# A change to a kernel

A Trainium2 kernel in Tile. Each change is traced through the code before it is run; then its result is given, and at the end why.

## The inputs

From the reference program:

~~~python
D_MODEL = 2048
BATCH = 1
SEQ = 512
DEPTH = 1
HEAD_DIM = 128
N_HEADS = D_MODEL // HEAD_DIM
N_HEADS_A = N_HEADS // 2
N_HEADS_B = N_HEADS - N_HEADS_A
WIDTH_A = N_HEADS_A * HEAD_DIM
WIDTH_B = N_HEADS_B * HEAD_DIM
DIL_CONFIGS = ((128, 1), (512, 4), (2048, 16))
DIL_BLOCK = 128
NSA_KV_GROUPS = 2
NSA_HPG = N_HEADS_B // NSA_KV_GROUPS
KV_WIDTH_B = NSA_KV_GROUPS * HEAD_DIM
CMP_BLOCK = 32
CMP_STRIDE = 16
CMP_HIDDEN = 2 * HEAD_DIM
SEL_BLOCK = 64
SEL_TOP_N = 16
SEL_FORCED_LOCAL = 2
SEL_Q_CHUNK = 64
FORCE_BONUS = 1.0e3
WIN_SIZE = 512
WIN_BLOCK = 128
N_GATES = 3
FFN_HIDDEN = -(-(8 * D_MODEL) // (3 * 256)) * 256
RMS_EPS = 1e-6
NEG_INF = -1e30
COL_SIZES = (WIDTH_A, WIDTH_A, WIDTH_A,
             WIDTH_B,
             KV_WIDTH_B, KV_WIDTH_B,
             KV_WIDTH_B, KV_WIDTH_B,
             KV_WIDTH_B, KV_WIDTH_B,
             N_HEADS_B * N_GATES)
P_IN = sum(COL_SIZES)
kernel_name = "hybrid_dilated_nsa_swiglu_block"
def setup_inputs(seed: int = 0) -> dict:
    key = jax.random.key(seed)
    ks = jax.random.split(key, 20)
    f32 = jnp.float32
    nrm = lambda k, shape, fan_in: jax.random.normal(k, shape, f32) * (fan_in ** -0.5)
    gain = lambda k, shape: 1.0 + 0.02 * jax.random.normal(k, shape, f32)
    return {
        "x": jax.random.normal(ks[0], (BATCH, SEQ, D_MODEL), f32),
        "norm1_g": gain(ks[1], (DEPTH, D_MODEL)),
        "w_in": nrm(ks[2], (DEPTH, D_MODEL, P_IN), D_MODEL),
        "cmp_pe_k": 0.1 * jax.random.normal(ks[3], (DEPTH, CMP_BLOCK, HEAD_DIM), f32),
        "cmp_w1_k": nrm(ks[4], (DEPTH, CMP_BLOCK * HEAD_DIM, CMP_HIDDEN), CMP_BLOCK * HEAD_DIM),
        "cmp_w2_k": nrm(ks[5], (DEPTH, CMP_HIDDEN, HEAD_DIM), CMP_HIDDEN),
        "cmp_pe_v": 0.1 * jax.random.normal(ks[6], (DEPTH, CMP_BLOCK, HEAD_DIM), f32),
        "cmp_w1_v": nrm(ks[7], (DEPTH, CMP_BLOCK * HEAD_DIM, CMP_HIDDEN), CMP_BLOCK * HEAD_DIM),
        "cmp_w2_v": nrm(ks[8], (DEPTH, CMP_HIDDEN, HEAD_DIM), CMP_HIDDEN),
        "grp_norm_a": gain(ks[9], (DEPTH, WIDTH_A)),
        "grp_norm_b": gain(ks[10], (DEPTH, WIDTH_B)),
        "w_out": nrm(ks[11], (DEPTH, WIDTH_A + WIDTH_B, D_MODEL), WIDTH_A + WIDTH_B),
        "norm2_g": gain(ks[12], (DEPTH, D_MODEL)),
        "w_gate": nrm(ks[13], (DEPTH, D_MODEL, FFN_HIDDEN), D_MODEL),
        "w_up": nrm(ks[14], (DEPTH, D_MODEL, FFN_HIDDEN), D_MODEL),
        "w_down": nrm(ks[15], (DEPTH, FFN_HIDDEN, D_MODEL), FFN_HIDDEN),
        "final_g": gain(ks[16], (D_MODEL,)),
    }
def setup_inputs(seed=0):
    import zlib
    import numpy as np
    out = dict(_drawn_inputs(seed))
    spreads = {}
    factors = {'norm1_g': 2.71,
     'cmp_pe_k': 8.0,
     'grp_norm_a': 15.389,
     'grp_norm_b': 15.802,
     'norm2_g': 5.2,
     'final_g': 8.433,
     'cmp_pe_v': 3.109}
    for name, (base, spread) in spreads.items():
        noise = np.random.default_rng([zlib.crc32(name.encode()), seed]).standard_normal(out[name].shape)
        drawn = base * np.exp(spread * noise) if base else spread * noise
        out[name] = __import__('jax').numpy.asarray(drawn.astype(out[name].dtype))
    for name, factor in factors.items():
        out[name] = (out[name] * factor).astype(out[name].dtype)
    return out
~~~

## The kernel

This version passes the check below. Parts that the changes do not touch are left out, as marked.

~~~python
import math
from collections import deque
from contextlib import ExitStack
import numpy as np
import concourse.bass as bass
import concourse.tile as tile
from concourse import mybir
from concourse._compat import with_exitstack
F32 = mybir.dt.float32
F32R = mybir.dt.float32r
AF = mybir.ActivationFunctionType
OP = mybir.AluOpType
S = 512
D = 2048
KB = D // 128
HD = 128
NH = 8
FF = 5632
FB = FF // 128
PH = 4
NPH = FB // PH
PASS2 = tuple(8 * b + a for a in range(8) for b in range(2))
EPS = 1e-6
BIG = 1e30
TWO = 1
AHEAD = (1, 2)
CLOSE = (1, 2, 3, 4)
OFF_QA, OFF_KA, OFF_VA, OFF_QB = 0, 1024, 2048, 3072
OFF_KC, OFF_VC, OFF_KS, OFF_VS, OFF_KW, OFF_VW, OFF_G = 4096, 4352, 4608, 4864, 5120, 5376, 5632
SM_G1, SM_G2, SM_GF, SM_GA, SM_GB, SM_PK, SM_PV = 0, 16, 32, 48, 56, 64, 96
NSM = 128
NCMP = 31
MH, ML, WH, WL = 32, 32, 16, 16
W1_AFTER = {"ks": (0, 0), "kw": (3, 3), "vs": (3, 3), "vw": (2, 2)}
def plan():
    p = [("c", u) for u in range(8)]
    n = 0
    for name in ("ks", "kw", "vs", "vw"):
        for half in range(2):
            p.append(("in", name, 0, half))
            for _ in range(W1_AFTER[name][half]):
                p.append(("w1", n))
                n += 1
    for j in range(NH):
        if j == 4:
            for name in ("ks", "kw", "vs", "vw"):
                for half in range(2):
                    p.append(("in", name, 1, half))
        for name in ("qb", "qa", "ka", "va"):
            for half in range(2):
                p.append(("in", name, j, half))
    for half in (1, 0):
        p += [("out", nb, half) for nb in (range(KB) if half else PASS2)]
    p += [("quad", f, q) for f in range(FB) for q in range(4)]
    return p
IN_OFF = {"ks": OFF_KS, "kw": OFF_KW, "vs": OFF_VS, "vw": OFF_VW, "qb": OFF_QB, "qa": OFF_QA,
          "ka": OFF_KA, "va": OFF_VA}
@with_exitstack
def block_kernel(ctx: ExitStack, tc: tile.TileContext, xt, wst, wdn, smalls, wg, w2c, bias, ident_in, out):
    nc = tc.nc
    ctx.enter_context(tc.manual_schedule())
    units = plan()
    pe, act, dve, pool_e, sp = nc.tensor, nc.scalar, nc.vector, nc.gpsimd, nc.sync
    base = ctx.enter_context(tc.tile_pool(name="base", bufs=1))
    wp = ctx.enter_context(tc.tile_pool(name="wp", bufs=1))
    ps = ctx.enter_context(tc.tile_pool(name="ps", bufs=1, space=bass.MemoryType.PSUM))
    def placed(pool, n, at, **kw):
        return pool.tile([128, n + 64], F32R, **kw)[:, at:at + n]
    sm = base.tile([128, NSM], F32, name="sm")
    ident = base.tile([128, 128], F32, name="ident")
    ones = base.tile([128, 128], F32, name="ones")
    slot = {x: base.tile([128, KB * S + 64], F32R, name="a" + x) for x in "hl"}
    ah = slot["h"][:, MH:MH + KB * S].rearrange("p (a b) -> p a b", b=S)
    al = slot["l"][:, ML:ML + KB * S].rearrange("p (a b) -> p a b", b=S)
    dve.memset(ones, 1.0)
    act.activation(ident[:, :1], ones[:, :1], AF.Copy)
    warm = ps.tile([128, 512], F32, tag="misc", name="warm")
    for _ in range(12):
        pe.matmul(warm[:, :128], ones, ones, start=True, stop=True)
    raws = {}
    state = {"dma": 0, "split": 0}
    LA = 4
    def load_to(n):
        while state["dma"] < min(n, len(units)):
            u = state["dma"]
            t = wp.tile([128, 1024], F32, tag="raw", name="raw", bufs=LA)
            for k in range(2 if u < TWO else 1):
                c = slice(512 * k, 512 * k + 512) if u < TWO else slice(0, 1024)
                sp.dma_start(t[:, c], wst[u][:, c])
            raws[u] = t
            state["dma"] += 1
    late = {}
    jobs = []
    todo_b = deque()
    lag = deque()
    def wsplit(even):
        return (placed(wp, 512, MH if even else WH, tag="wh", name="wh", bufs=5),
                placed(wp, 512, ML if even else WL, tag="wl", name="wl", bufs=5))
    class Job:
        def __init__(self, src, prep=None, post=None, load=None, dst=None, even=False):
            self.src, self.prep, self.post, self.load, self.dst, self.even = src, prep, post, load, dst, even
        def first(self):
            if self.load:
                self.load()
            if self.prep:
                self.prep()
            self.h, self.l = self.dst() if self.dst else wsplit(self.even)
            act.activation(self.h, self.src(), AF.Copy)
        def second(self):
            dve.tensor_tensor(self.l, self.src(), self.h.bitcast(F32), op=OP.subtract)
            if self.post:
                self.post()
    def half_of(u, k):
        return lambda: raws[u][:, 512 * k:512 * k + 512]
    for u, d in enumerate(units):
        if d[0] != "quad":
            for k in range(2):
                jobs.append(Job(half_of(u, k), load=lambda u=u: load_to(u + 1), even=True))
    n_plain = len(jobs)
    total = n_plain + 14 * FB + KB * NPH
    def split_to(n):
        while state["split"] < min(n + 1, len(jobs)):
            i = state["split"]
            jobs[i].first()
            if i:
                jobs[i - 1].second()
            state["split"] += 1
            if state["split"] == total:
                jobs[i].second()
    def mm3(o, wh, wl, mh, ml, start, stop):
        pe.matmul(o, wh, mh, start=start, stop=False)
        pe.matmul(o, wh, ml, start=False, stop=False)
        pe.matmul(o, wl, mh, start=False, stop=stop)
    pos = {"half": 0}
    side_hook = [lambda: None]
    def next_half():
        i = pos["half"]
        pos["half"] += 1
        split_to(i + (AHEAD[i] if i < len(AHEAD) else 3 if i < len(jobs) - KB - 1 else 4))
        if i < n_plain:
            load_to(i // 2 + LA)
        while lag and lag[0][0] <= i:
            lag.popleft()[1]()
        j = jobs[i]
        return j.h, j.l
    def later(n, f):
        i = len(lag)
        while i and lag[i - 1][0] > pos["half"] + n:
            i -= 1
        lag.insert(i, (pos["half"] + n, f))
    def flush():
        while lag:
            lag.popleft()[1]()
    def run_unit(subs):
        for k in range(0, len(subs), 4):
            h, l = next_half()
            for s in range(4):
                o, mh, ml, st, sp_ = subs[k + s]
                mm3(o, h[:, 128 * s:128 * s + 128], l[:, 128 * s:128 * s + 128], mh, ml, st, sp_)
                if s % 2:
                    side_hook[0]()
    class Rsqrt:
        def __init__(self, cols, width, eps=None):
            nt = len(cols)
            p = ps.tile([128, 512], F32, tag="misc", name="prs")
# ... lines 166 to 168 left out
            rs = base.tile([128, 8, 8], F32, tag="rs", name="rs", bufs=2)
# ... lines 170 to 179 left out
        def invert(self):
            dve.tensor_tensor(self.z, self.v, self.y, op=OP.mult)
            dve.tensor_scalar(self.v, self.v, EPS, None, op0=OP.mult)
    class Spread:
        def __init__(self, col):
            self.n = col.shape[-1]
            self.r = base.tile([128, 512], F32, tag="r", name="r", bufs=1)
            for t in range(self.n):
                dve.tensor_scalar(self.r[:, 128 * t:128 * t + 128], ident, col[:, t:t + 1], None, op0=OP.mult)
        def __call__(self, copy=True, tag="misc", bufs=1):
            pb = ps.tile([128, 512], F32, tag=tag, name="prb", bufs=bufs)
            for t in range(self.n):
                c = slice(128 * t, 128 * t + 128)
                pe.matmul(pb[:, c], ones, self.r[:, c], start=True, stop=True)
            if not copy:
                return pb
            act.activation(self.r[:, :128 * self.n], pb[:, :128 * self.n], AF.Copy)
            return self.r
    def tokens(*accs):
        return [[a[:, 128 * t:128 * t + 128] for a in accs] for t in range(accs[0].shape[-1] // 128)]
    def split_act(i, src, gain):
        act.activation(ah[:, i, :], src, AF.Copy, scale=gain)
        dve.scalar_tensor_tensor(al[:, i, :], src, gain, ah[:, i, :].bitcast(F32), op0=OP.mult,
                                 op1=OP.subtract)
    attn = ExitStack()
    ap_ = attn.enter_context(tc.tile_pool(name="attn", bufs=1))
    osb = ap_.tile([128, KB, S], F32, name="osb")
    gates = ap_.tile([128, 4, 32], F32, name="gates")[:, :, :24]
    kc = ap_.tile([128, 64], F32, name="kc")
    acc = ap_.tile([128, 2, S], F32, name="acc")
    cmp_ = ExitStack()
    cp = cmp_.enter_context(tc.tile_pool(name="cmp", bufs=1))
    kvs = cp.tile([128, 2, 2, 16, 2, 2, 32], F32R, name="kvs")
    wgt = cp.tile([128, KB, 24], F32, name="wgt")
    wgs = cp.tile([128, KB, 2, 24], F32R, name="wgs")
    w2 = osb[:, 0, :].rearrange("p (a b) -> p a b", a=4)
    hids = osb[:, 1, :].rearrange("p (s h) -> p s h", s=2)
    hidt = [osb[:, 2, :128].rearrange("p (a r b) -> p a r b", a=2, r=1),
            osb[:, 3, :384].rearrange("p (a g r b) -> p a g r b", a=2, g=2, r=3)]
    def tmp(name="tmp"):
        return ap_.tile([128, S], F32, tag="tmp", name=name, bufs=3)
    sp.dma_start(sm, smalls)
    xc = {}
    def load_x(k):
        t = tmp("xc")
        sp.dma_start(t, xt[k])
        xc[k] = t
# ... lines 227 to 229 left out
    pc = [ps.tile([128, 512], F32, tag=t, name="pc", bufs=2) for t in ("proj", "proj", "sc", "sc")]
    def square(k, x):
        t = acc[:, 0, :] if k == 0 else cp.tile([128, S], F32, tag="ku", name="xsq", bufs=2)
        act.activation(t, x, AF.Square)
        if k:
            dve.tensor_tensor(acc[:, 0, :], acc[:, 0, :], t, op=OP.add)
    for k in range(KB):
        x = xc.pop(k)
        split_act(k, x, sm[:, SM_G1 + k:SM_G1 + k + 1])
        later(0 if k < KB - 1 else -1, lambda k=k, x=x: square(k, x))
        if k + 2 < KB:
            load_x(k + 2)
# ... lines 242 to 251 left out
    pg = ps.tile([128, 512], F32, tag="o", name="pg")
# ... lines 253 to 259 left out
    def kv_low():
        if pend:
            l, u, h = pend.pop()
            dve.tensor_tensor(l, u, h.bitcast(F32), op=OP.subtract)
    def kv_part(s, g, v):
# ... lines 265 to 269 left out
        u = cp.tile([128, S], F32, tag="ku", name="ku", bufs=2)
        uv = u.rearrange("p (i c) -> p i c", i=16)
        n = 32 - v
        if v:
            pool_e.memset(uv[:, :, 31:], 0.0)
        dve.tensor_tensor(uv[:, :, :n], tv[:, :, v:], sm[:, c:c + 16, None].to_broadcast([128, 16, n]), op=OP.add)
        h, l = (kvs[:, s, v, :, i, g, :] for i in range(2))
        act.activation(h, uv, AF.Copy)
# ... lines 278 to 284 left out
    def task():
        (tasks.popleft() if tasks else kv_low)()
    side_hook[0] = task
    def gates_out():
        t = tmp()
        dve.tensor_tensor(t[:48, :], pg[:48, :], r1[:48, :], op=OP.mult)
        p = ps.tile([128, 4, 128], F32, tag="misc", name="pgt")
        for b in range(4):
            pe.transpose(p[:, b, :48], t[:48, 128 * b:128 * b + 128], ident[:48, :48])
        act.activation(gates, p[:, :, :24], AF.Copy)
        dve.tensor_tensor(gates, gates, p[:, :, 24:48], op=OP.add)
        act.activation(gates, gates, AF.Sigmoid)
    hid = {}
    def w1_unit(n):
        s, i = divmod(n, 8)
        if n == 0:
            hid[0] = ps.tile([128, 512], F32, tag="t", name="phid", bufs=2)
            hid[1] = ps.tile([128, 512], F32, tag="t", name="phid", bufs=2)
# ... lines 303 to 314 left out
    def compressed(s):
        pt = ps.tile([128, 512], F32, tag="misc", name="phidt")
# ... lines 317 to 330 left out
        p2 = ps.tile([128, 512], F32, tag="misc", name="pcmp")
# ... lines 332 to 344 left out
    def in_unit(p, half):
        run_unit([(p, ah[:, 8 * half + k, :], al[:, 8 * half + k, :], half == 0 and k == 0,
                   half == 1 and k == 7) for k in range(8)])
    def kvq(tag):
        return ap_ if tag[1] in "sw" else late["pool"]
    def evac(p, tag, scale=None, keep=False):
        t = tmp()
        if scale is None:
            dve.tensor_tensor(t, p, r1, op=OP.mult)
        else:
            dve.scalar_tensor_tensor(t, p, scale, r1, op0=OP.mult, op1=OP.mult)
        ph, pl = (MH, ML) if tag[0] == "k" else (WH, WL)
        h = placed(kvq(tag), S, ph, tag=tag + "h", name=tag + "h")
        l = placed(kvq(tag), S, pl, tag=tag + "l", name=tag + "l")
        act.activation(h, t, AF.Copy)
        dve.tensor_tensor(l, t, h.bitcast(F32), op=OP.subtract)
        return (h, l, t) if keep else (h, l)
    def evac_v(p):
        t = tmp()
        dve.tensor_tensor(t, p, r1, op=OP.mult)
        return t
    def v_turn(t, tag):
        p = ps.tile([128, 512], F32, tag="misc", name="pv")
        for b in range(4):
            pe.transpose(p[:, 128 * b:128 * b + 128], t[:, 128 * b:128 * b + 128], ident)
        h = placed(kvq(tag), S, WH, tag=tag + "h", name=tag + "h")
        l = placed(kvq(tag), S, WL, tag=tag + "l", name=tag + "l")
        act.activation(h, p, AF.Copy)
        dve.tensor_tensor(l, p, h.bitcast(F32), op=OP.subtract)
        return (h, l)
    SCALE = -1.0 / math.sqrt(HD)
    def load_bias(i):
        b = late["pool"].tile([128, 640], F32, tag="bias", name="bias", bufs=2)
        sp.dma_start(b, bias[i])
        return b
    class Att:
        def __init__(self, kind, q, k, v, bias_t, gate, o, first, last, done=None):
            self.kind, self.q, self.k, self.v, self.bias = kind, q, k, v, bias_t
            self.gate, self.o, self.first, self.last, self.done = gate, o, first, last, done
            self.e = {}
            self.s_steps = [self.cmp_s] if kind == "cmp" else [lambda: self.s([3]), lambda: self.s([2]),
                                                               lambda: self.s([1, 0])]
            self.t_steps = [self.cmp_t, self.cmp_pv] if kind == "cmp" else [
                lambda: self.t([3]), lambda: self.t([2]), lambda: self.t([1, 0]), self.pv]
        def scale_rows(self, e, den, t, guard):
            if guard:
                dve.tensor_scalar(den, den, 1e-30, None, op0=OP.max)
            dve.reciprocal(den, den)
            if self.gate is None:
                dve.tensor_scalar(e, e, den, None, op0=OP.mult)
            else:
                dve.tensor_scalar(e, e, den, gates[:, t, self.gate:self.gate + 1], op0=OP.mult, op1=OP.mult)
        def s(self, tiles):
            p = ps.tile([128, 512], F32, tag="sc", name="psc", bufs=2)
            e = late["pool"].tile([128, 128 * sum(t + 1 for t in tiles)], F32, tag=f"e{tiles[0]}", name="e")
            st = late["pool"].tile([128, 4], F32, tag="st", name="st", bufs=4)
# ... lines 401 to 421 left out
        def t(self, tiles):
            p = ps.tile([128, 512], F32, tag="t", name="pt", bufs=2)
# ... lines 424 to 437 left out
        def pv(self):
            vh, vl = self.v()
            if self.first:
                self.o["p"] = ps.tile([128, 512], F32, tag="o", name="po")
            p = self.o["p"]
            for b in range(4):
                q0 = min(b, 2)
                n = 4 - q0
                mh = et_h[:, 3 * b + q0:3 * b + 4, :]
                ml = et_l[:, 3 * b + q0:3 * b + 4, :]
                mm3(p[:, 128 * q0:512], vh[:, 128 * b:128 * b + 128], vl[:, 128 * b:128 * b + 128], mh, ml,
                    self.first and b == 0, self.last and b == 3)
            if self.last:
                self.done(p)
        def cmp_s(self):
            p = ps.tile([128, 512], F32, tag="sc", name="psc", bufs=2)
            e = late["pool"].tile([128, 4, 32], F32, tag="ec", name="ec")
            e3 = late["e3"]
            st = late["pool"].tile([128, 16], F32, tag="stc", name="stc", bufs=2)
            q = self.q[2]
            for t in range(4):
                pe.matmul(p[:, 32 * t:32 * t + 32], q[:, 128 * t:128 * t + 128], self.k, start=True, stop=True)
            for t in range(4):
                dve.tensor_tensor_reduce(e[:, t, :NCMP], p[:, 32 * t:32 * t + NCMP],
                                         self.bias[:, 512 + 32 * t:512 + 32 * t + NCMP], 1.0, 1e29, OP.add,
                                         OP.min, st[:, t:t + 1])
                act.activation(e[:, t, :NCMP], e[:, t, :NCMP], AF.Exp, bias=st[:, t:t + 1], scale=-1.0,
                               accum_out=st[:, 4 + t:5 + t])
            dve.tensor_scalar(st[:, 4:8], st[:, 4:8], 1e-30, None, op0=OP.max)
            dve.reciprocal(st[:, 4:8], st[:, 4:8])
            for t in range(4):
                dve.tensor_scalar(e3[:, t, :, :NCMP], e[:, t, None, :NCMP].to_broadcast([128, 3, NCMP]),
                                  st[:, 4 + t:5 + t], gates[:, t, self.gate:self.gate + 1],
                                  op0=OP.mult, op1=OP.mult)
        def cmp_t(self):
            p = ps.tile([128, 512], F32, tag="t", name="pt", bufs=2)
            for t in range(4):
                pe.transpose(p[:96, 128 * t:128 * t + 128], late["e3"][:, t, :, :], ident)
            src = p.rearrange("p (b q) -> p b q", q=128)
            act.activation(et_h[:96, 0:4, :], src[:96], AF.Copy)
            dve.tensor_tensor(et_h[64:96, 0:4, :], src[64:96], et_h[64:96, 0:4, :].bitcast(F32), op=OP.subtract)
        def cmp_pv(self):
            self.o["p"] = ps.tile([128, 512], F32, tag="o", name="po")
            pe.matmul(self.o["p"], self.v(), et_h[:96, 0:4, :], start=True, stop=False)
    queue = deque()
    now = [0]
    cur = {"s": None, "t": None, "ready": deque(), "turn": 0}
    SLACK = 2
    def step():
        now[0] += 1
        for _ in range(2):
            turn = cur["turn"]
            cur["turn"] ^= 1
            if turn == 0:
                if cur["t"] is None and cur["ready"] and cur["ready"][0][0] + SLACK < now[0]:
                    cur["t"] = cur["ready"].popleft()[1]
                    cur["ti"] = 0
                    cur["tat"] = -9
                a = cur["t"]
                if a is not None:
                    is_pv = cur["ti"] == len(a.t_steps) - 1
                    if is_pv and (cur["tat"] + SLACK > now[0] or (a.v is not None and not a.v.ready())):
                        continue
                    a.t_steps[cur["ti"]]()
                    cur["tat"] = now[0]
                    cur["ti"] += 1
                    if cur["ti"] == len(a.t_steps):
                        cur["t"] = None
                    return True
            else:
                if cur["s"] is None and queue and len(cur["ready"]) == 0:
                    if isinstance(queue[0], Att):
                        cur["s"] = queue.popleft()
                        cur["si"] = 0
                    else:
                        queue.popleft()()
                        return True
                a = cur["s"]
                if a is not None:
                    t = cur["t"]
                    if t is not None and t.kind != "cmp" and a.kind != "cmp" and cur["ti"] <= cur["si"]:
                        continue
                    a.s_steps[cur["si"]]()
                    cur["si"] += 1
                    if cur["si"] == len(a.s_steps):
                        cur["s"] = None
                        cur["ready"].append((now[0], a))
                    return True
        return False
    def idle():
        return not queue and cur["s"] is None and cur["t"] is None and not cur["ready"]
    class V:
        def __init__(self, x=None):
            self.x = x
        def ready(self):
            return self.x is not None
        def __call__(self):
            return self.x
    first_acc = {0: True, 1: True}
    def head_done(i, grp):
        def f(p):
            act.activation(osb[:, i, :], p, AF.Copy)
            a = acc[:, grp, :]
            if first_acc[grp]:
                act.activation(a, p, AF.Square)
                first_acc[grp] = False
            else:
                t = tmp("osq")
                act.activation(t, p, AF.Square)
                pool_e.tensor_tensor(a, a, t, op=OP.add)
        return f
    def proj_block(upto=None):
        return ps.tile([128, 512], F32, tag="proj", name="pp", bufs=2)
    kv = {}
    n1 = 0
    def kv_group(g, w1):
        nonlocal n1
        for name in ("ks", "kw", "vs", "vw"):
            p = proj_block()
            for half in range(2):
                in_unit(p, half)
                if w1:
                    if name == "ks" and half == 0:
                        gates_out()
                    if W1_AFTER[name][half]:
                        while tasks or pend:
                            task()
                    for _ in range(W1_AFTER[name][half]):
                        w1_unit(n1)
                        n1 += 1
                        if n1 in (10, 12):
                            next(comp[0], None)
            if name[0] == "k":
                kv[name] = evac(p, name)
            else:
                kv[name] = V()
                t = evac_v(p)
                queue.append(lambda t=t, name=name, v=kv[name]: setattr(v, "x", v_turn(t, name)))
    kv_group(0, True)
    cmp_.close()
    late["pool"] = attn.enter_context(tc.tile_pool(name="attn2", bufs=1))
    et_h = placed(late["pool"], 13 * 128, MH, name="et_h").rearrange("p (a b) -> p a b", b=128)
    et_l = placed(late["pool"], 13 * 128, ML, name="et_l").rearrange("p (a b) -> p a b", b=128)
    late["e3"] = late["pool"].tile([128, 4, 3, 32], F32, name="ecs")
    dve.memset(late["e3"], 0.0)
    dve.memset(et_h[:, 11, :].bitcast(F32), 0.0)
    dve.memset(et_l[:, 11, :].bitcast(F32), 0.0)
    for _ in range(2):
        queue.appendleft(lambda: next(comp[1], None))
    side_hook[0] = step
    for j in range(NH):
        if j == 4:
            kv_group(1, False)
        g = j // 4
        bb = load_bias(8 + j)
        ba = load_bias(j)
        p = proj_block()
        for half in range(2):
            in_unit(p, half)
        q = evac(p, "qb", SCALE, True)
        o = {}
        queue.append(Att("cmp", q, kc[:, 32 * g:32 * g + 32],
                         V(et_h[:96, 7 + 3 * g, :]), bb, 3 * j, o, True, False))
        queue.append(Att("sel", q, kv["ks"], kv["vs"], bb, 3 * j + 1, o, False, False))
        queue.append(Att("win", q, kv["kw"], kv["vw"], bb, 3 * j + 2, o, False, True, head_done(8 + j, 1)))
        p = proj_block()
        for half in range(2):
            in_unit(p, half)
        q = evac(p, "qa", SCALE)
        p = proj_block()
        for half in range(2):
            in_unit(p, half)
        k = evac(p, "ka")
        v = V()
        queue.append(Att("dil", q, k, v, ba, None, {}, True, True, head_done(j, 0)))
        p = proj_block()
        for half in range(2):
            in_unit(p, half)
            if j == NH - 1 and half == 0:
                for i in range(8):
                    later(i // 2, lambda i=i: split_act(i, osb[:, 8 + i, :], sm[:, SM_GB + i:SM_GB + i + 1]))
        t = evac_v(p)
        queue.append(lambda t=t, v=v: setattr(v, "x", v_turn(t, "va")))
    base_u = units.index(("quad", 0, 0))
    dn_loads = deque((p, nb) for p in range(NPH - 1) for nb in range(KB))
    dn = {}
    def load_dn():
        if dn_loads:
            k = dn_loads.popleft()
            dn[k] = wp.tile([128, 512], F32, tag="rawd", name="rawd", bufs=2)
            sp.dma_start(dn[k], wdn[k[0], k[1]])
    fin = []
    def load_fin(n):
        while len(fin) < min(n, KB // 2):
            k = 2 * len(fin)
            fin.append(wp.tile([128, 1024], F32, tag="raw", name="fin", bufs=LA))
            sp.dma_start(fin[-1].rearrange("p (n c) -> p n c", n=2), wdn[NPH - 1, k:k + 2].rearrange("n p c -> p n c"))
    def quad_jobs(f, order):
        u = base_u + 4 * f
        def q(i, k):
            return raws[u + i][:, 512 * k:512 * k + 512]
        def comb(o, a, b, op):
            return lambda: dve.tensor_tensor(o(), a(), b(), op=op)
        def nxt(i):
            return lambda: load_to(u + 4 + i + 1)
        r = {}
        for k in range(2):
            A11, A21, A22, A12 = (lambda i=i, k=k: q(i, k) for i in range(4))
            if f == 0:
                def s1(A11=A11, A21=A21, A22=A22):
                    comb(A11, A11, A21, OP.subtract)()
                    comb(A21, A21, A22, OP.add)()
                r["P1", k] = Job(A11, load=nxt(-1))
                r["P5", k] = Job(A21, prep=s1)
                r["P7", k] = Job(A11)
                r["P4", k] = Job(A22)
            else:
                r["P1", k] = Job(A11)
                r["P7", k] = Job(A11, prep=comb(A11, A11, A21, OP.subtract))
                r["P4", k] = Job(A22, post=comb(A21, A21, A22, OP.add))
                r["P5", k] = Job(A21)
            r["P6", k] = Job(A22, prep=comb(A22, A22, A11, OP.subtract))
            r["P2", k] = Job(A12)
            r["P3", k] = Job(A12, prep=comb(A12, A12, A22, OP.subtract))
        if f + 1 < FB:
            if f == 0:
                r["P6", 1].post = nxt(1)
                r["P3", 1].post = nxt(3)
            else:
                r["P6", 1].post = nxt(0)
                r["P5", 1].post = nxt(1)
                r["P3", 1].post = nxt(3)
        else:
            r["P6", 1].post = lambda: load_fin(1)
            r["P5", 1].post = lambda: load_fin(2)
            r["P3", 1].post = lambda: load_fin(LA)
        r["P1", 0].even = f in (1, 2) or f % 8 == 5
        return [r[p, k] for p in order for k in range(2)]
    ORDER0 = ("P1", "P5", "P2", "P7", "P4", "P6", "P3")
    ORDER = ("P1", "P7", "P4", "P6", "P5", "P2", "P3")
    def dn_job(p, nb):
        return Job(lambda: dn[p, nb], post=load_dn)
    def kept(nb):
        def f():
            t, n = ("", nb) if nb < 8 else ("B11" if nb < 12 else "T1", nb % 4)
            return tuple(slot[t + x][:, at + 512 * n:at + 512 * n + 512] for x, at in (("h", WH), ("l", WL)))
        return f
    sched = []
    for f in range(FB):
        qj = quad_jobs(f, ORDER if f else ORDER0)
        p = f // PH - 1
        nb = 0
        for i, name in enumerate(ORDER if f else ORDER0):
            sched.append(("q", f, name))
            jobs += qj[2 * i:2 * i + 2]
            if f and f % PH == 0 and i:
                for _ in range(3 if i < 5 else 4):
                    if nb < KB:
                        sched.append(("d", p, nb))
                        jobs.append(dn_job(p, nb))
                        nb += 1
    for nb in range(KB):
        jobs.append(Job(lambda nb=nb: fin[nb // 2][:, 512 * (nb % 2):512 * (nb % 2) + 512], dst=kept(nb),
                        post=(lambda nb=nb: load_fin(nb // 2 + LA + 1)) if nb % 2 else None))
    load_dn()
    load_dn()
    def out_unit(half, tag="proj"):
        p = ps.tile([128, 512], F32, tag=tag, name="pab", bufs=2)
        c = 8 - 8 * half
        run_unit([(p, ah[:, c + k, :], al[:, c + k, :], k == 0, k == 7) for k in range(8)])
        return p
    rest = {}
    def close_attention():
        side_hook[0] = lambda: None
        def norms():
            r = rest["r"] = Rsqrt(tokens(acc[:, 0, :]) + tokens(acc[:, 1, :]), NH * HD)
            r.invert()
        def turn_a():
            rest["a"] = Spread(rest["r"].z[:, :4])
        def turn_q():
            r = rest["r"]
            rest["a"] = rest["a"](False, "o")
            dve.tensor_tensor(r.z[:, 4:], r.y[:, 4:], r.z[:, :4], op=OP.mult)
            rest["q"] = Spread(r.z[:, 4:])
        def close():
            rest["q"] = rest["q"]()
            attn.close()
            ffn = rest["ffn"] = ctx.enter_context(tc.tile_pool(name="ffn", bufs=1))
            for name in ("B11", "T1", "B21", "T4"):
                for x in "hl":
                    slot[name + x] = ffn.tile([128, 2048 + 64], F32R, name=name + x)
                term[name] = tuple(slot[name + x][:, at:at + 2048].rearrange("p (a b) -> p a b", b=256)
                                   for x, at in (("h", MH), ("l", ML)))
            rest["hs"] = ffn.tile([128, KB, S], F32, name="hs")
            for nb in range(KB):
                sp.dma_start(rest["hs"][:, nb, :], xt[nb])
            for nb, p in pab:
                later(nb // 2, lambda nb=nb, p=p: add_b(nb, p))
        for i in range(8):
            later(i // 2, lambda i=i: split_act(8 + i, osb[:, i, :], sm[:, SM_GA + i:SM_GA + i + 1]))
        for n, f in zip(CLOSE, (norms, turn_a, turn_q, close)):
            later(n, f)
    def last_steps():
        step()
        if idle():
            close_attention()
    def add_b(nb, p):
        h = rest["hs"][:, nb, :]
        dve.tensor_tensor(h, h, rest["a"], op=OP.mult)
        dve.tensor_tensor(p, p, rest["q"], op=OP.mult)
        dve.tensor_tensor(h, h, p, op=OP.add)
# ... lines 749 to 751 left out
    for nb in range(KB):
        while "hs" not in rest and (nb == 4 and not idle() or nb == 2 and (queue or cur["s"])):
            step()
        p = out_unit(1, ("proj", "sc", "t")[nb // 2 % 3])
        if "hs" in rest:
            later(0, lambda nb=nb, p=p: add_b(nb, p))
        else:
            pab.append((nb, p))
# ... lines 760 to 762 left out
    def ft(name="ft"):
        return ffn.tile([128, S], F32, tag="ft", name=name, bufs=2)
    sacc = ft("sacc")
    LO, HI = slice(0, 256), slice(256, 512)
    def gain2(nb):
        return sm[:, SM_G2 + nb:SM_G2 + nb + 1]
    def high(name, n, src, gain=1.0):
        act.activation(term[name][0][:, n, :], src, AF.Copy, scale=gain)
    def low(name, n, src, gain=None):
        h, l = (a[:, n, :] for a in term[name])
        if gain is None:
            dve.tensor_tensor(l, src, h.bitcast(F32), op=OP.subtract)
        else:
            dve.scalar_tensor_tensor(l, src, gain, h.bitcast(F32), op0=OP.mult, op1=OP.subtract)
    def terms(nb):
        h, k, n = hs[:, nb, :], hs[:, nb % 8, :], nb % 8
        g, gk = gain2(nb), gain2(nb % 8)
        sq = ps.tile([128, S], F32, tag="sc", name="sq", bufs=2)
        t = ps.tile([128, S], F32, tag="t", name="tm", bufs=2)
        def stt(o, a, b, op):
            dve.scalar_tensor_tensor(o, a, b, t[:, LO] if op != OP.bypass else t[:, HI], op0=OP.mult, op1=op)
        def sums():
            if nb:
                dve.tensor_tensor(sacc, sacc, sq, op=OP.add)
        def squares():
            act.activation(sq if nb else sacc, h, AF.Square)
        if nb < 8:
            def s1():
                dve.tensor_tensor(t[:, LO], h[:, HI], h[:, LO], op=OP.subtract)
                squares()
                high("B11", n, h[:, LO], g)
                high("T1", n, t[:, LO], g)
            def s2():
                sums()
                low("B11", n, h[:, LO], g)
                low("T1", n, t[:, LO], g)
            return [s1, s2]
        def s1():
            squares()
            act.activation(t[:, LO], k[:, HI], AF.Copy, scale=gk)
            high("B21", n, h[:, LO], g)
        def s2():
            dve.scalar_tensor_tensor(t[:, LO], h[:, HI], g, t[:, LO], op0=OP.mult, op1=OP.subtract)
            sums()
            low("B21", n, h[:, LO], g)
            high("T3", n, t[:, LO])
        def s3():
            dve.scalar_tensor_tensor(t[:, HI], k[:, LO], gk, t[:, LO], op0=OP.mult, op1=OP.add)
            low("T3", n, t[:, LO])
            high("T2", n, t[:, HI])
        def s4():
            dve.scalar_tensor_tensor(t[:, LO], h[:, LO], g, t[:, HI], op0=OP.mult, op1=OP.subtract)
            low("T2", n, t[:, HI])
            high("T4", n, t[:, LO])
        def s5():
            low("T4", n, t[:, LO])
        return [s1, s2, s3, s4, s5]
    for i in range(KB):
        nb = PASS2[i]
        p = out_unit(0)
        later(0, lambda nb=nb, p=p: dve.tensor_tensor(hs[:, nb, :], hs[:, nb, :], p, op=OP.add))
        for i, f in enumerate(terms(nb)):
            later(i + 1, f)
    for n in range(8):
        later(4 + n, lambda n=n: high("B22", n, hs[:, 8 + n, HI], gain2(8 + n)))
        later(5 + n, lambda n=n: low("B22", n, hs[:, 8 + n, HI], gain2(8 + n)))
    OPERAND = {"P1": "B11", "P2": "B21", "P3": "B22", "P4": "T4", "P5": "T1", "P6": "T2", "P7": "T3"}
    banks = {n: ps.tile([128, 512], F32, tag=t, name=n, bufs=2)
             for n, t in (("P1", "proj"), ("P7", "proj"), ("P4", "sc"), ("P6", "sc"), ("P3", "t"))}
    banks["P5"] = ps.tile([128, 512], F32, tag="o", name="P5")
    dbanks = {}
    st = {}
    def product(f, name):
        key = {"P2": "P1", "P3": "P5" if f else "P3"}.get(name, name)
        if key == name:
            st[key] = banks[name]
        p = st[key][:, :256]
        th, tl = term[OPERAND[name]]
        for k in range(2):
            h, l = next_half()
            for s in range(4):
                mm(p, h[:, 128 * s:128 * s + 128], l[:, 128 * s:128 * s + 128], th[:, 4 * k + s, :],
                   tl[:, 4 * k + s, :], key == name and k == 0 and s == 0, k == 1 and s == 3)
    def mm(o, wh, wl, mh, ml, start, stop):
        pe.matmul(o, wh, mh, start=start, stop=False, skip_group_check=True)
        pe.matmul(o, wh, ml, start=False, stop=False, skip_group_check=True)
        pe.matmul(o, wl, mh, start=False, stop=stop, skip_group_check=True)
    def finish(f, g, u, c):
        g, u = g[:, c], u[:, c]
        h, l = ah[:, 12 + f % PH, c], al[:, 12 + f % PH, c]
        act.activation(g, g, AF.Silu)
        def up():
            dve.tensor_tensor(u, u, g, op=OP.mult)
            act.activation(h, u, AF.Copy)
        n = 0 if c == LO else 1
        later(n, up)
        later(n + 1, lambda: dve.tensor_tensor(l, u, h.bitcast(F32), op=OP.subtract))
    def after(f, name):
        def x(k):
            return st[k][:, :256]
        def add(o, a, b):
            dve.tensor_tensor(o, a, b, op=OP.add)
        g, u = st.get("g"), st.get("u")
        if name == "P1":
            st["g"] = ft()
            st["u"] = ft() if f else None
            act.activation(st["g"][:, LO], x("P1"), AF.Copy)
        elif name == "P6":
            add(g[:, HI], g[:, LO], x("P6"))
            add(u[:, LO], g[:, HI], x("P7"))
            if not f:
                dve.tensor_tensor(g[:, LO], x("P1"), st["r2"][:, LO], op=OP.mult)
                add(u[:, HI], u[:, LO], x("P5"))
                add(u[:, LO], u[:, LO], x("P4"))
                add(g[:, HI], g[:, HI], x("P5"))
        elif name == "P5":
            add(u[:, HI], u[:, LO], x("P5"))
            add(u[:, LO], u[:, LO], x("P4"))
        elif name == "P2":
            dve.tensor_tensor(g[:, LO], x("P1"), st["r2"][:, LO], op=OP.mult)
            if f == FB - 1:
                finish(f, g, u, LO)
        elif name == "P3":
            add(g[:, HI], g[:, HI], x("P5" if f else "P3"))
            dve.tensor_tensor(g[:, HI], g[:, HI], st["r2"][:, HI], op=OP.mult)
            finish(f, g, u, HI if f == FB - 1 else slice(0, 512))
    def down(ph, nb):
        n = nb % (3 if ph else 2)
        if n not in dbanks:
            dbanks[n] = banks["P3"] if not n else (ps.tile([128, 512], F32, tag="t", name="pd", bufs=2) if n == 1 else
                                                ps.tile([128, 512], F32, tag="misc", name="pd"))
        p = dbanks[n]
        h, l = next_half()
        for i in range(PH):
            mm3(p, h[:, 128 * i:128 * i + 128], l[:, 128 * i:128 * i + 128], ah[:, 12 + i, :], al[:, 12 + i, :],
                i == 0, i == PH - 1)
        def add():
            if not ph:
                dve.tensor_tensor(hs[:, nb, :], hs[:, nb, :], st["inv"], op=OP.mult)
            dve.tensor_tensor(hs[:, nb, :], hs[:, nb, :], p, op=OP.add)
        later(1, add)
    for kind, a, b in sched:
        if kind == "d":
            down(a, b)
            continue
        f, name = a, b
        product(f, name)
        if f == 0:
            if name == "P7":
                r = st["rs2"] = Rsqrt(tokens(sacc), D, rab.v[:, :4])
                r.invert()
                dve.tensor_tensor(r.z, r.z, rab.y[:, :4], op=OP.mult)
            if name == "P6":
                st["inv"] = Spread(st["rs2"].z)(False)
                st["r2"] = Spread(st["rs2"].y)(tag="t", bufs=2)
                st["u"] = ft()
            if name in ("P1", "P6", "P3"):
                later(0 if name == "P1" else 1, lambda name=name: after(0, name))
        elif name in ("P1", "P6", "P5", "P2", "P3"):
            later({(FB - 1, "P2"): 0, (FB - 1, "P3"): 3}.get((f, name), 1), lambda f=f, name=name: after(f, name))
    def last():
        todo = deque()
        sacc = ft("sacc")
        sqt = ft("sqt")
        eps = st["rs2"].v
        w = {}
        sq = deque()
        def scaled(r, nb, n, th):
            h = hs[:, nb:nb + n, (LO, HI)[th]]
            dve.tensor_tensor(h, h, r[:, None, :256].to_broadcast([128, n, 256]), op=OP.mult)
            sp.dma_start(out[th, :, nb:nb + n, :], h)
        def square(nb, th):
            c = (LO, HI)[th]
            h = hs[:, nb, c]
            if nb == 0:
                act.activation(sacc[:, c], h, AF.Square)
            else:
                t = sqt[:, (LO, HI)[nb % 2]]
                act.activation(t, h, AF.Square)
                if nb < KB - 1:
                    (dve if nb > 12 else pool_e).tensor_tensor(sacc[:, c], sacc[:, c], t, op=OP.add)
            act.activation(h, h, AF.Copy, scale=sm[:, SM_GF + nb:SM_GF + nb + 1])
        r = None
        for th in range(2):
            c = (LO, HI)[th]
            for nb in range(KB):
                p = ps.tile([128, 512], F32, tag=("proj", "sc", "t")[nb % 3], name="pl", bufs=2)
                if not th:
                    w[nb] = next_half()
                wh, wl = w[nb]
                for i in range(PH):
                    mm3(p[:, :256], wh[:, 128 * i:128 * i + 128], wl[:, 128 * i:128 * i + 128],
                        ah[:, 12 + i, c], al[:, 12 + i, c], i == 0, i == PH - 1)
                if th and nb == 3:
                    r = Rsqrt(tokens(sacc[:, LO], sqt[:, HI]), D, eps[:, :2])
                h = hs[:, nb, c]
                for _ in range((1, 0, 2)[(2, 4).index(nb) + 1 if th and nb in (2, 4) else 0]):
                    if sq:
                        square(*sq.popleft())
                dve.tensor_tensor(h, h, p[:, :256], op=OP.add)
                sq.append((nb, th))
                if th and nb == 4:
                    r = Spread(r.y)
                if th and nb == 5:
                    r = r()
                    todo.extend((r, k, 2, 0) for k in range(0, KB, 2))
                if todo:
                    scaled(*todo.popleft())
        while sq:
            square(*sq.popleft())
        r = Rsqrt(tokens(sacc[:, HI], sqt[:, HI]), D, eps[:, 2:])
        r = Spread(r.y)(False)
        for k, n in ((0, 2), (2, 2), (4, 4), (8, 4), (12, 4)):
            scaled(r, k, n, 1)
    flush()
    last()
def _constants():
    ident = np.eye(128, dtype=np.float32)
    slopes = 2.0 ** (-8.0 * np.arange(1, 17) / 16.0)
    p = np.arange(128)[:, None]
    r = p - (np.arange(512)[None, :] - 384)
    mult = ((r <= 128).astype(np.float64) + (r % 4 == 0) + (r % 16 == 0)) * (r >= 0)
    logm = np.where(mult > 0, np.log(np.maximum(mult, 1)), 0.0)
    t = 128 * np.arange(4)[None, :, None] + p[:, :, None]
    rc = t - (16 * np.arange(32)[None, None, :] + 31)
    bias = np.zeros((16, 128, 640), np.float32)
    for j in range(8):
        sa, sb = slopes[2 * j], slopes[2 * j + 1]
        bias[j, :, :512] = np.where(mult > 0, sa * r - logm, BIG)
        bias[8 + j, :, :512] = np.where(r >= 0, sb * r, BIG)
        bias[8 + j, :, 512:] = np.where(rc >= 0, sb * rc, BIG).reshape(128, 128)
    return ident, bias
def _layout(a):
    x = np.asarray(a["x"])[0]
    xt = np.ascontiguousarray(x.T).reshape(16, 128, 512)
    units = plan()
    w_in, w_out = np.asarray(a["w_in"])[0], np.asarray(a["w_out"])[0]
    w_gate, w_up, w_down = (np.asarray(a[k])[0] for k in ("w_gate", "w_up", "w_down"))
    w1 = [np.asarray(a[k])[0] for k in ("cmp_w1_k", "cmp_w1_v")]
    wst = np.empty((len(units), 128, 1024), np.float32)
    def cols(w, c, half):
        return w[1024 * half:1024 * half + 1024, c:c + 128].reshape(8, 128, 128).transpose(1, 0, 2)
    for i, u in enumerate(units):
        if u[0] == "c":
            b = w_in[256 * u[1]:256 * u[1] + 256, OFF_KC:OFF_KC + 512].reshape(2, 128, 512).transpose(1, 0, 2)
        elif u[0] == "w1":
            s, n = divmod(u[1], 8)
            b = w1[s][512 * n:512 * n + 512].reshape(4, 128, 256).transpose(1, 0, 2)
        elif u[0] == "in":
            b = cols(w_in, IN_OFF[u[1]] + 128 * u[2], u[3])
        elif u[0] == "out":
            b = cols(w_out, 128 * u[1], u[2])
        else:
            b = cols((w_gate, w_up)[u[2] in (1, 2)], 128 * u[1], u[2] > 1)
        wst[i] = b.reshape(128, 1024)
    wdn = np.ascontiguousarray(w_down.reshape(NPH, PH, 128, KB, 128).transpose(0, 3, 2, 1, 4))
    wdn = wdn.reshape(NPH, KB, 128, 512)
    sm = np.zeros((128, NSM), np.float32)
    for off, k, n in ((SM_G1, "norm1_g", 16), (SM_G2, "norm2_g", 16), (SM_GF, "final_g", 16),
                      (SM_GA, "grp_norm_a", 8), (SM_GB, "grp_norm_b", 8)):
        sm[:, off:off + n] = np.asarray(a[k]).reshape(n, 128).T
    for off, k in ((SM_PK, "cmp_pe_k"), (SM_PV, "cmp_pe_v")):
        sm[:, off:off + 32] = np.asarray(a[k])[0].T
    wg = np.ascontiguousarray(w_in[:, OFF_G:OFF_G + 24].reshape(16, 128, 24).transpose(1, 0, 2))
    w2 = np.stack([np.asarray(a[k])[0].reshape(2, 128, 128) for k in ("cmp_w2_k", "cmp_w2_v")])
    w2 = np.ascontiguousarray(w2.reshape(4, 128, 128).transpose(1, 0, 2))
    ident, bias = _constants()
    return {"xt": xt, "wst": wst, "wdn": wdn, "smalls": sm, "wg": wg, "w2c": w2, "bias": bias, "ident_in": ident}
_OUT = (2, 128, KB, 256)
def kernel(**inputs):
    import concourse.bacc as _bacc
    from concourse.bass_utils import run_bass_kernel_spmd as _run
    nc = _bacc.Bacc("TRN2", target_bir_lowering=False, num_devices=1,
                    dynamic_dma_scratch_size=2048)
    laid = _layout(inputs)
    arrays, args = {}, []
    for name, a in laid.items():
        arrays[f"in_{name}_dram"] = a
        args.append(nc.dram_tensor(f"in_{name}_dram", a.shape, mybir.dt.from_np(a.dtype),
                                   kind="ExternalInput").ap())
    args.append(nc.dram_tensor("out_0_dram", _OUT, F32, kind="ExternalOutput").ap())
    with tile.TileContext(nc) as tc:
        block_kernel(tc, *args)
    r = _run(nc, [arrays], core_ids=[0])
    y = r.results[0]["out_0_dram"].reshape(_OUT)
    y = y.transpose(0, 3, 2, 1)
    return np.ascontiguousarray(y.reshape(1, S, D))
~~~

## The check

Each version is built for the chip and then run in the instruction-level simulator with its race detector on. The run must end, and the outputs must be finite and agree with the reference within bounds. A version can fail by a data race, a semaphore race, a deadlock, NaN or inf, wrong values, a read of memory that it has not written, or a refusal by the build. The simulator fills memory that was never written with NaN and refuses most reads of bytes that still belong to an earlier tile. Tile gives a tile its slot at its first write; tiles of one tag take their slots in the order in which the code first writes them, while other ready work may be reordered; a deadlock over slots is found when the kernel is built.

## Change 1, to the kernel above

~~~diff
--- before.py
+++ after.py
@@ -31,7 +31,7 @@
 NSM = 128
 NCMP = 31
 MH, ML, WH, WL = 32, 32, 16, 16
-W1_AFTER = {"ks": (0, 0), "kw": (3, 3), "vs": (3, 3), "vw": (2, 2)}
+W1_AFTER = {"ks": (0, 0), "kw": (0, 3), "vs": (4, 3), "vw": (3, 3)}
 def plan():
     p = [("c", u) for u in range(8)]
     n = 0
@@ -557,7 +557,7 @@
             for half in range(2):
                 in_unit(p, half)
                 if w1:
-                    if name == "ks" and half == 0:
+                    if name == "kw" and half == 0:
                         gates_out()
                     if W1_AFTER[name][half]:
                         while tasks or pend:
@@ -615,7 +615,7 @@
             in_unit(p, half)
             if j == NH - 1 and half == 0:
                 for i in range(8):
-                    later(i // 2, lambda i=i: split_act(i, osb[:, 8 + i, :], sm[:, SM_GB + i:SM_GB + i + 1]))
+                    later((0, 0, 0, 1, 1, 1, 2, 3)[i], lambda i=i: split_act(i, osb[:, 8 + i, :], sm[:, SM_GB + i:SM_GB + i + 1]))
         t = evac_v(p)
         queue.append(lambda t=t, v=v: setattr(v, "x", v_turn(t, "va")))
     base_u = units.index(("quad", 0, 0))
@@ -972,7 +972,7 @@
             square(*sq.popleft())
         r = Rsqrt(tokens(sacc[:, HI], sqt[:, HI]), D, eps[:, 2:])
         r = Spread(r.y)(False)
-        for k, n in ((0, 2), (2, 2), (4, 4), (8, 4), (12, 4)):
+        for k, n in ((0, 4), (4, 4), (8, 4), (12, 2), (14, 2)):
             scaled(r, k, n, 1)
     flush()
     last()
~~~

### Trace

1. Diff, hunk by hunk.
 - Hunk 1: `W1_AFTER` becomes kw (0, 3), vs (4, 3), vw (3, 3). It is read by `plan()`, `kv_group` and, through `plan()`, `_layout`. It touches the unit order of `wst`, tags "raw", "wh" and "wl", the hid banks in tag "t", and `comp[0]`.
 - Hunk 2: `gates_out()` moves from after ks half 0 to after kw half 0. It touches `pg` (tag "o"), a `tmp`, one "misc" bank, `gates` and `r1`.
 - Hunk 3: delays for `split_act(i)` go from 0,0,1,1,2,2,3,3 to 0,0,0,1,1,1,2,3. It touches `ah`, `al` and `osb[:, 8+i]`.
 - Hunk 4: the last output groups become (0,4), (4,4), (8,4), (12,2), (14,2).

2. Do the w1 counts still agree? Old: 3+3+3+3+2+2 = 16. New: 0+3+4+3+3+3 = 16. `plan()` numbers w1 units after each ("in", name, 0, half). `kv_group` calls `in_unit` and then `w1_unit(n1)` the same number of times. `_layout` fills `wst[i]` from the same `plan()`, so jobs, loads and uses stay aligned; `n_plain` and the `quad` base are unchanged.

3. Is `kvs` complete when w1 unit 0 runs? kw half 0 has count 0, so its drain is skipped. Unit 0 now follows kw half 1, where `while tasks or pend: task()` precedes `w1_unit(0)`. The drain still comes before the first use.

4. Can kw's first matmul meet a "proj" bank still owed to `pc` readers? Before it come ks's two units, each with four hooks (s = 1, 3 in two groups), so 8 tasks, as before. The removed kw half 0 drain stood after those 8 tasks, so it freed nothing for kw's first matmuls. The position relative to that first write is unaltered.

5. Where do the `comp[0]` calls land? n1 after kw half 1 is 3, after vs half 0 is 7, after vs half 1 is 10 (first call), and in vw half 0 it reaches 12 (second call); vw half 1 ends at 16. Units 0..7 (s = 0) are past before n1 = 10, and unit 15 is past before the queued `comp[1]` calls. The second call now follows `evac_v` of vs and half of vw. Printed code between the calls writes no "misc" tile: `in_unit` uses "proj", `evac_v` a `tmp`, and the vs `v_turn` is only queued. The bodies of `compressed` and `w1_unit` are partly left out; whether they take `tmp` tiles is not shown.

6. Does moving `gates_out` break a reader or owner? `gates` is first read in `cmp_s`, reached only after `side_hook[0] = step`. `pg` keeps the "o" bank; the next printed "o" write is `cmp_pv`, later. `r1` is read by ks `evac`, now ahead of `gates_out`. `gates_out` only reads `r1`, so it was never its producer; tag "r" is next taken by a `Spread` near the end of attention. `pgt` in "misc" is written and read before the first `comp[0]` call. The gates `tmp` is consumed at once. `cmp_.close()` still comes later. Closed.

7. Are `osb[:, 8+i]` traced as written before the earlier splits? Let P be the half index after va half 0 of j = 7. Splits 0..2 run at P, 3..5 at P+1, 6 at P+2 and 7 at P+3. Split 7 is unchanged, so head 15's win must already be done by P+3. Between the `pv` of head 14 and that of head 15 lie dil's 4 t-steps, cmp's 2, sel's 4 and win's 4: 14 actions. A hook runs one action, and each half has two hooks, so 14 actions span about 7 halves. Head 14 is thus done near P-4, before P+2; heads 10, 12 and 13 are earlier still.

8. Do those splits overwrite `ah` too early or feed too late? va half 1 reads `ah[8..15]`; rows 0..7 had their last reader in va half 0, already traced, so Tile orders the overwrite. The first `out_unit(1)` reads rows 0..3 after the pops at P+2 and rows 4..7 after those at P+3. Rows 0..3 are split by P+1, rows 4..6 by P+2 and row 7 at P+3. Equal delays keep insertion order in `later`.

9. Does the final loop cover the output? 0-3, 4-7, 8-11, 12-13 and 14-15 make 16 blocks, no overlap. `r` is one PSUM bank, broadcast over n up to 4, a shape used before; `h` is SBUF, so each VectorE multiply has one PSUM input, which the Trainium skill's PSUM page permits. Every `square` is drained earlier.

10. Forecast: nothing found fails. The riskiest new access is split 6 reading `osb[:, 14]` one half sooner; the FIFO order of `queue` with 14 actions before head 15's `pv` closes it. The remaining doubt is the unseen body of `compressed` around its later second call. A pass is expected.

Verdict before the run: it passes the check (chance of passing: 87 in 100).

### Result

The version passed the check. It also gave the right result on a Trainium2 chip.

## Why change 1 passed

A near version read memory that it had not written, or went out of bounds:

~~~text
RuntimeError: Attempt to read data for sbuf tensor osb_89 (id: 11) accessed memory that's uninitialized
~~~

From that version to this one:

~~~diff
--- before.py
+++ after.py
@@ -616,5 +616,5 @@
             if j == NH - 1 and half == 0:
                 for i in range(8):
-                    later(i // 3, lambda i=i: split_act(i, osb[:, 8 + i, :], sm[:, SM_GB + i:SM_GB + i + 1]))
+                    later((0, 0, 0, 1, 1, 1, 2, 3)[i], lambda i=i: split_act(i, osb[:, 8 + i, :], sm[:, SM_GB + i:SM_GB + i + 1]))
         t = evac_v(p)
         queue.append(lambda t=t, v=v: setattr(v, "x", v_turn(t, "va")))
~~~

The riskiest edit is the list of delays in `later((0, 0, 0, 1, 1, 1, 2, 3)[i], ...)`. Each callback is queued at half P, the one after va half 0 of j = 7, and popped by `next_half` at P plus its delay, before the matmuls of the half it is popped in. It reads `osb[:, 8 + i, :]`, which only `head_done(8 + i, 1)` fills, when that head's win `pv` runs from `step`.

Near version and passing version differ only in that line. `i // 3` gives 0,0,0,1,1,1,2,2, so only i = 7 moves: P+2 there, P+3 here, as in the original `i // 2`. The message names `osb`, not the row; since i = 7 alone differs, it is `osb[:, 15, :]`, read before head 15's `pv` had written it. Each half has two hooks, each at most one action, so that `pv` comes in the hooks between the pops at P+2 and P+3.

i = 6 keeps P+2, and head 14 finishes many halves earlier. The splits still precede the matmuls of the first `out_unit(1)` that read them: rows 0..3, read in half P+2, are split by P+1, and rows 4..7, read in half P+3, by the pops at P+3. The check's rule on unwritten memory decides, with the order in the code. The change also gave the right result on the chip.

The trace in hindsight. Step 7 decided it: the one late row keeps its delay, and head 14 ends well before P+2. Its count is short. "14 actions" covers only t-steps. `cur["s"]` starts only when `cur["ready"]` is empty, so cmp's 1, sel's 3 and win's 3 s-steps of j = 7 also fall in that window: at least 21 actions, so at least about 10 halves, not "about 7 halves". Head 14 is therefore earlier than "near P-4", which strengthens the conclusion. Step 10 named split 6; the row with no slack is split 7, kept at 3. Steps 3 to 6 lean on left-out lines (`tasks`, `r1`, `w1_unit`, `compressed`); the pass settles the doubt over the later second `comp[0]` call.

To carry over. When a change moves callbacks queued with `later` to an earlier half, place the last producer's step between the pops of consecutive halves and check each row on its own, the last one first.
